# A change to a kernel

A Trainium2 kernel in raw Bass. Each change is traced through the code before it is run; then its result is given, and at the end why.

## The inputs

From the reference program:

~~~python
D_MODEL = 1024
BATCH = 1
SEQ = 512
DEPTH = 1
D_MIX = D_MODEL
N_GROUPS = 4
GROUP = D_MIX // N_GROUPS
HEAD_DIM = 64
LRU_BLOCKS = GROUP // HEAD_DIM
LRU_BLOCK_DIM = GROUP // LRU_BLOCKS
LRU_CONV = 4
LRU_C = 8.0
SC_CONV = 3
FOX_HEADS = GROUP // HEAD_DIM
NSA_HEADS = GROUP // HEAD_DIM
CMP_LEN = 32
CMP_STRIDE = 16
CMP_HIDDEN = 128
SLC_BLOCK = 64
SLC_TOPK = 16
WINDOW = 512
Q_BLOCK = 128
REL_BUCKETS = 32
REL_MAX_DIST = 128
D_FF = ((8 * D_MODEL // 3 + 255) // 256) * 256
NEG_INF = -1e30
BIG = 1e30
RMS_EPS = 1e-6
C_LRU_X = 0
C_LRU_G = C_LRU_X + GROUP
C_SC_B = C_LRU_G + GROUP
C_SC_C = C_SC_B + GROUP
C_SC_X = C_SC_C + GROUP
C_FOX_Q = C_SC_X + GROUP
C_FOX_K = C_FOX_Q + GROUP
C_FOX_V = C_FOX_K + GROUP
C_FOX_F = C_FOX_V + GROUP
C_NSA_Q = C_FOX_F + FOX_HEADS
C_NSA_KV = C_NSA_Q + GROUP
C_NSA_G = C_NSA_KV + 6 * HEAD_DIM
N_IN = C_NSA_G + 3 * NSA_HEADS
DEPTH_2 = 2
GRID_W = 64
CTX_LEN = 256
N_AB_LAYERS = (DEPTH_2 + 1) // 2
N_C_LAYERS = DEPTH_2 // 2
def setup_inputs(seed=0):
    out = dict(first_inputs(seed))
    for name, value in second_inputs(seed + 1).items():
        if name != "x":
            out[name + "_2"] = value
    return out
def setup_inputs(seed=0):
    import zlib
    import numpy as np
    out = dict(_drawn_inputs(seed))
    spreads = {}
    factors = {'lru_b_gates': 5.811,
     'fox_qk_norm': 3.736,
     'nsa_qk_norm': 3.867,
     'nsa_gate_bias': 8.0,
     'norm_ffn': 3.215,
     'norm1_g_2': 3.195,
     'rw_w2_2': 5.145,
     'rw_ln_w_2': 24.126,
     'rw_ln_b_2': 55.111,
     'mla_g_qa_2': 8.0,
     'mla_w_q_up_2': 2.976,
     'mla_g_kva_2': 6.112,
     'mla_g_q_2': 8.0,
     'mla_g_k_2': 8.0,
     'gqa_g_q_2': 8.0,
     'gqa_g_k_2': 8.0,
     'norm2_g_2': 3.938,
     'rw_k_k_2': 4.29,
     'router_b_2': 4.476}
    for name, (base, spread) in spreads.items():
        noise = np.random.default_rng([zlib.crc32(name.encode()), seed]).standard_normal(out[name].shape)
        drawn = base * np.exp(spread * noise) if base else spread * noise
        out[name] = jnp.asarray(drawn.astype(out[name].dtype))
    for name, factor in factors.items():
        out[name] = (out[name] * factor).astype(out[name].dtype)
    return out
~~~

## The kernel

This version passes the check below. Parts that the changes do not touch are left out, as marked.

~~~python
from contextlib import ExitStack, nullcontext
import numpy as np
import concourse.bass as bass
from concourse import mybir
P = 128
F32 = mybir.dt.float32
F32R = mybir.dt.float32r
U32 = mybir.dt.uint32
I32 = mybir.dt.int32
ALU = mybir.AluOpType
ACT = mybir.ActivationFunctionType
AX_X = mybir.AxisListType.X
D = 1024
KT = D // P
# ... lines 15 to 51 left out
        self.kern = k
# ... lines 53 to 67 left out
    def tensor(self, pe):
        pass
# ... lines 70 to 86 left out
    def n(self):
        return len(self.order)
    def take(self, n):
        first = self.n
        self.order += range(self.at, self.at + n)
        self.at += n
        return first
    def hold(self):
        first = self.n
        self.order += [None] * SLOTS
        return first
    def take_listed(self, entries, skip):
        first = self.n
        self.order += entries
        self.at += skip
        return first
def segments(tokens):
# ... lines 104 to 109 stand in the diff
        self.gain, self.ones, self.shift, self.parts = gain, ones, shift, parts
        self.first, self.end = segs[0][0], segs[-1][1]
        self.W = W = 256 if len(segs) == 2 else P
        self.blocks = [(a, a + W) for a in range(self.first, self.end, W)]
        self.runs = [(a, b, (a - self.first) // W, (b - a) // W) for a, b in segs]
        self.width = tiles // group * W
        self.squares = [self.count(f"norm_squares_{x}", n) for x, n in
                        (("act", tiles - len(self.by_vector)), ("dve", len(self.by_vector)))]
        self.sums, self.roots = self.count("norm_sums", 1), self.count("norm_roots", 1)
        self.inverses, self.spread = self.count("norm_inverses", 1), self.count("norm_spread", 1)
        self.scaled = self.count("norm_scaled", tiles)
        self.ready = self.count("norm_shifted", tiles) if shift is not None else self.scaled
        if parts is not None:
            self.rounded = self.count("operand_rounded", tiles)
    @property
    def by_vector(self):
        return [t for t in range(self.tiles) if t % 3 == 2]
    def sum_bank(self, j, g, n=1):
        return self.kern.ps[0][32 * j:32 * j + 32, g * self.W:(g + n) * self.W]
    def root(self, lo, hi):
        return self.kern.rstd[lo:hi, 0, 0:self.width]
    def tensor(self, pe):
        t_, ident = self.nc.tensor, self.kern.ident
        for t in range(self.tiles):
            s, base = self.squares[t in self.by_vector]
            pe.wait_ge(s, base + (self.by_vector.index(t) if t in self.by_vector else t - t // 3) + 1)
            for j, (a, b) in enumerate(self.blocks):
# ... lines 137 to 148 stand in the diff
            if t not in self.by_vector:
                s_.activation(self.dst[:, t, toks], self.src[:, t, toks], ACT.Square).then_inc(self.squares[0][0], 1)
        act.wait_ge(self.sums[0], self.sums[1] + 1)
        n = 32 * len(self.blocks)
        s_.activation(self.root(0, n), self.kern.ps[0][0:n, 0:self.width], ACT.Sqrt,
                      bias=self.kern.eps[0:n, 0:1]).then_inc(self.roots[0], 1)
        for t in range(self.tiles):
            if self.shift is not None:
                act.wait_ge(self.scaled[0], self.scaled[1] + t + 1)
                for a, b, _, _ in self.runs:
                    last = s_.activation(self.dst[:, t, a:b], self.dst[:, t, a:b], ACT.Identity, bias=self.shift(t, a))
                act.drain().then_inc(self.ready[0], 1)
            elif self.parts is not None:
                act.wait_ge(self.scaled[0], self.scaled[1] + t + 1)
            if self.parts is not None:
                s_.activation(self.parts[0][:, t, :], self.dst[:, t, toks], ACT.Copy).then_inc(self.rounded[0], 1)
    def rest(self, eng, me, t):
# ... lines 166 to 176 left out
        dve.wait_ge(self.spread[0], self.spread[1] + 1)
        for t in range(self.tiles):
            g = t // self.group
            for a, b, j, n in self.runs:
                shape = lambda x: x.rearrange("p (n w) -> p n w", n=n)
                v.scalar_tensor_tensor(out=shape(self.dst[:, t, a:b]), in0=shape(self.src[:, t, a:b]), scalar=self.gain(t, a),
                                       in1=self.kern.psum[:, 4 + j:4 + j + n, g * W:(g + 1) * W], op0=ALU.mult, op1=ALU.mult)
            dve.drain().then_inc(self.scaled[0], 1)
        if self.parts is not None:
            for t in range(self.REST_BY_POOL, self.tiles):
                self.rest(v, dve, t)
    def gpsimd(self, pool):
        if self.parts is not None:
            for t in range(self.REST_BY_POOL):
                self.rest(self.nc.gpsimd, pool, t)
class Split(Stage):
    def __init__(self, k, src, hi, lo, tiles=KT):
# ... lines 194 to 199 stand in the diff
    def vector(self, dve):
        for t in range(self.tiles):
            dve.wait_ge(self.rounded[0], self.rounded[1] + t + 1)
            self.nc.vector.tensor_tensor(out=self.lo[:, t, :], in0=self.src[:, t, :], in1=self.hi[:, t, :].bitcast(F32),
                                         op=ALU.subtract)
class Project(Stage):
    def __init__(self, k, src, segs, tiles, out, at, gate=None, heads=False):
        super().__init__(k)
        self.src, self.segs, self.tiles, self.out, self.gate, self.heads = src, segs, tiles, out, gate, heads
        self.items = -(-tiles // 2)
        self.first = k.ring.take(self.items)
        self.w_hi = k.part_r(at, 2, KT, P)
        k.tally.claim("weights_used", self.items)
        self.groups = [(t, s) for t in range(tiles) for s in segs]
        self.rounded, self.split = self.count("tile_rounded", tiles), self.count("tile_split", tiles)
        self.summed = self.count("tile_summed", len(self.groups))
        self.moved = [self.count(f"tile_moved_{e}", (len(self.groups) + 1 - e) // 2) for e in (0, 1)]
# ... lines 217 to 222 left out
    def tensor(self, pe):
        hi, lo = self.src
        for n, (t, (a, b)) in enumerate(self.groups):
            if n % len(self.segs) == 0:
                pe.wait_ge(self.split[0], self.split[1] + t + 1)
            if n >= 8:
                s, base = self.moved[n % 2]
                pe.wait_ge(s, base + (n - 8) // 2 + 1)
            w_hi, w_lo = self.w_hi[:, t % 2], self.tile_weights(self.kern.slots_r, t)
            passes = [(w, x, kt) for kt in range(KT) for w, x in ((w_hi, hi), (w_hi, lo), (w_lo, hi))]
            for i, (w, x, kt) in enumerate(passes):
                last = self.nc.tensor.matmul(self.bank(n), w[:, kt, :], x[:, kt, a:b], start=(i == 0),
                                             stop=(i == len(passes) - 1))
            last.then_inc(self.summed[0], 1)
            if n % len(self.segs) == len(self.segs) - 1 and (t % 2 or t == self.tiles - 1):
                pe.drain().then_inc(self.tally.sem("weights_used"), 1)
# ... lines 239 to 292 left out
    def tensor(self, pe):
        n = 0
        for i, cols in enumerate(self.cols):
            w = self.kern.slot_ready(pe, self.first + i).rearrange("p (k c) -> p k c", k=KT)
            for t in self.token_tiles:
                if n >= 4:
                    pe.wait_ge(self.moved[0], self.moved[1] + n - 3)
                for kt in range(KT):
                    last = self.nc.tensor.matmul(self.bank(n), self.src[:, kt, t * P:(t + 1) * P], w[:, kt, 0:cols],
                                                 start=(kt == 0), stop=(kt == KT - 1))
                last.then_inc(self.summed[0], 1)
                n += 1
            pe.drain().then_inc(self.tally.sem("weights_used"), 1)
# ... lines 306 to 337 left out
    def tensor(self, pe):
        nc, kern, ns = self.nc, self.kern, self.ns
        def body(i, chunks):
            units = [(c, s) for c in range(chunks) for s in range(ns)]
            def weights(item, **shape):
                pe.wait_ge(self.split[0], i * 6 + (self.split[1] + item - self.first + 1))
                return [w.rearrange("p (k c) -> p k c", **shape) for w in
                        (kern.w_hi[:, item % 3, :], kern.slots_r[:, item % SLOTS, :])]
            def products(bank, w, x, n):
                for k in range(n):
                    for j, (p, q) in enumerate(((0, 0), (0, 1), (1, 0))):
                        last = nc.tensor.matmul(bank, w(p, k), x(q, k), start=(k == j == 0), stop=(k == n - 1 and j == 2))
                return last
            def gate_up(v):
                c, s = units[v]
                a, b = self.segs[s]
                u = i * (2 * ns) + v
                for which in (0, 1):
                    w = weights(self.item(chunks, c, which), k=KT)
                    for ft in (0, 1):
                        if which == 0:
                            pe.wait_ge(self.raw[0], u * 2 + (self.raw[1] + ft - 1))
                        last = products(self.gu_bank(which, ft)[:, 0:b - a], lambda p, k: w[p][:, k, ft * P:(ft + 1) * P],
                                        lambda q, k: self.src[q][:, k, a:b], KT)
                        if which:
                            last.then_inc(self.gu[0], 1)
                if s == ns - 1:
                    pe.drain().then_inc(self.tally.sem("weights_used"), 2)
            def down(v):
                c, s = units[v]
                a, b = self.segs[s]
                u = i * (2 * ns) + v
                w = weights(self.item(chunks, c, 2), k=2)
                pe.wait_ge(self.hid[0], u * 2 + (self.hid[1] + 2))
                for n in range(KT):
                    pe.wait_ge(self.added[0], u * 8 + (self.added[1] + n - (1 if n < 2 else 2)))
                    products(kern.ps[5 + n % 3][:, 0:b - a], lambda p, k: w[p][:, k, n * P:(n + 1) * P],
                             lambda q, k: kern.hidden[q][:, v % 2, k, 0:b - a], 2).then_inc(self.down[0], 1)
                if s == ns - 1:
                    pe.drain().then_inc(self.tally.sem("weights_used"), 1)
            gate_up(0)
            for v in range(1, len(units)):
                gate_up(v)
                down(v - 1)
            down(len(units) - 1)
        self.turns(pe, body)
    def scalar(self, act):
        nc, kern, ns = self.nc, self.kern, self.ns
# ... lines 386 to 414 left out
        nc, kern, ns = self.nc, self.kern, self.ns
# ... lines 416 to 490 left out
class HeadNorm(Stage):
    def __init__(self, k, units, d, work, eps=None):
# ... lines 493 to 495 left out
        widths = sorted({x.shape[-1] for x, _ in units})
# ... lines 497 to 517 left out
        x = self.units[n][2]
        return self.squares[0:self.d, n % 4, 0:x.shape[-1]]
    def bank(self, n):
        return self.kern.ps[2 + n % 6]
    def scalar(self, act):
        nc, kern = self.nc, self.kern
        nc.scalar.activation(self.ident_r, kern.ident, ACT.Copy).then_inc(self.hot[0], 1)
        for g, w in enumerate(self.widths):
            for n, (ug, j, x, _) in enumerate(self.units):
                if ug == g and n % 2 == 0:
                    if n >= 4:
                        act.wait_ge(self.sum[0], self.sum[1] + n - 3)
                    nc.scalar.activation(self.square_of(n), x, ACT.Square).then_inc(self.sq[0][0], 1)
            act.wait_ge(self.sum[0], self.sum[1] + self.ends(g))
            nc.scalar.activation(self.root_of(g), kern.ps[g][:, 0:w], ACT.Sqrt, bias=self.eps[:, 0:1],
                                 scale=1.0 / self.d).then_inc(self.root[0], 1)
        for g, w in enumerate(self.widths):
            act.wait_ge(self.inv[0], self.inv[1] + g + 1)
# ... lines 536 to 541 stand in the diff
            w, last = self.widths[g], len(self.groups[g]) - 1
# ... lines 543 to 548 stand in the diff
            if j == 0:
                pe.wait_ge(self.lo[0], self.lo[1] + g + 1)
            if n >= 6:
                pe.wait_ge(self.done[0], self.done[1] + n - 5)
            w, r = self.widths[g], self.row(j)
            hot = self.ident_r[:, r:r + 1].broadcast_to([P, P])
            for part in (0, 1):
# ... lines 556 to 561 stand in the diff
            if n % 2:
                if n >= 4:
                    dve.wait_ge(self.sum[0], self.sum[1] + n - 3)
                v.tensor_tensor(out=self.square_of(n), in0=x, in1=x, op=ALU.mult).then_inc(self.sq[1][0], 1)
        for g, w in enumerate(self.widths):
            dve.wait_ge(self.root[0], self.root[1] + g + 1)
            v.reciprocal(self.root_of(g), self.root_of(g)).then_inc(self.inv[0], 1)
            dve.drain()
            dve.wait_ge(self.hi[0], self.hi[1] + g + 1)
            v.tensor_tensor(out=self.parts[:, g, 1, 0:w], in0=self.root_of(g), in1=self.parts[:, g, 0, 0:w].bitcast(F32),
                            op=ALU.subtract).then_inc(self.lo[0], 1)
        for n, (g, j, x, gain) in enumerate(self.units):
            dve.wait_ge(self.spread[0], self.spread[1] + n + 1)
            v.scalar_tensor_tensor(out=x, in0=x, scalar=gain, in1=self.bank(n)[0:d, 0:self.widths[g]], op0=ALU.mult,
                                   op1=ALU.mult).then_inc(self.done[0], 1)
class HeadNormOne(Stage):
    def __init__(self, k, units, ones, d, eps=None):
        super().__init__(k)
# ... lines 580 to 587 left out
        nc, kern, d = self.nc, self.kern, self.d
# ... lines 589 to 602 left out
    def tensor(self, pe):
        kern, d = self.kern, self.d
        for n, (x, _) in enumerate(self.units):
            w = x.shape[-1]
            pe.wait_ge(self.sq[0], self.sq[1] + n + 1)
            if n >= 4:
                pe.wait_ge(self.root[0], self.root[1] + n - 3)
            self.nc.tensor.matmul(kern.ps[n % 4][0:d, 0:w], self.ones, kern.scratch[0:d, n % 2, 0:w],
                                  start=True, stop=True).then_inc(self.sum[0], 1)
    def vector(self, dve):
        kern, d = self.kern, self.d
        for n, (x, gain) in enumerate(self.units):
            r = kern.scratch[0:d, 2 + n % 2, 0:x.shape[-1]]
            dve.wait_ge(self.root[0], self.root[1] + n + 1)
            self.nc.vector.reciprocal(r, r)
            dve.drain()
            self.nc.vector.scalar_tensor_tensor(out=x, in0=x, scalar=gain, in1=r, op0=ALU.mult,
                                                op1=ALU.mult).then_inc(self.done[0], 1)
class Rope(Stage):
    def __init__(self, k, units, rot_t, cos, sin, d):
        super().__init__(k)
        self.units, self.rot_t, self.cos, self.sin, self.d = units, rot_t, cos, sin, d
        self.rot = self.count("rope_rotated", len(units))
        self.scaled = self.count("rope_scaled", len(units))
        self.done = self.count("rope_done", len(units))
# ... lines 628 to 638 stand in the diff
                pool.wait_ge(self.done[0], self.done[1] + n - 3)
            self.nc.gpsimd.tensor_tensor(out=self.straight(n), in0=x, in1=self.cos, op=ALU.mult).then_inc(self.scaled[0], 1)
    def vector(self, dve):
        v, d = self.nc.vector, self.d
        def rotated(n):
            dve.wait_ge(self.rot[0], self.rot[1] + n + 1)
            t = self.kern.ps[n % 4][0:d, :]
            v.tensor_tensor(out=t, in0=t, in1=self.sin, op=ALU.mult)
            dve.drain()
        rotated(0)
        for n, x in enumerate(self.units):
            if n + 1 < len(self.units):
                rotated(n + 1)
            dve.wait_ge(self.scaled[0], self.scaled[1] + n + 1)
            v.tensor_tensor(out=x, in0=self.straight(n), in1=self.kern.ps[n % 4][0:d, :], op=ALU.add).then_inc(self.done[0], 1)
class Attention(Stage):
    def __init__(self, k, d, keys, kv_heads, per_kv, q_tiles, q, key, value, out, bias=None, factor=None, add=False, ada=None, ada_at=0):
# ... lines 656 to 672 left out
    def tensor(self, pe):
        nc, kern = self.nc, self.kern
        pt = kern.psum[:, 4:6, :].rearrange("p a b -> p (a b)")
        def scores(hk, u, par):
            pe.wait_ge(self.staged[0], u + (self.staged[1] + 1))
            s = self.s_psum(par)
            for a in range(0, self.keys, 512):
                b = min(a + 512, self.keys)
                last = nc.tensor.matmul(s[:, a:b], kern.q_stage[0:self.d, par, :], self.key(hk, a, b),
                                        start=True, stop=True)
            last.then_inc(self.scores[0], 1)
        def turn(hk, ahead):
            for v, (h, t, u, par) in enumerate(self.units(hk)):
                pe.wait_ge(self.exped[0], u + (self.exped[1] + 1))
                pe.wait_ge(self.copied[0], u + self.copied[1])
                for i, n in self.kts:
                    last = nc.tensor.transpose(pt[0:n, i * P:i * P + P], self.probs[:, par, i * P:i * P + n],
                                               kern.ident)
                last.then_inc(self.turned[0], 1)
                if ahead or v + 2 < self.per:
                    scores(hk + (v + 2) // self.per, u + 2, par)
                if self.ada is not None:
                    self.ada.products(pe, self.ada_at + u)
                    if self.ada_at + u:
                        self.ada.turn(pe, self.ada_at + u - 1)
                    if self.ada_at + u == self.ada.n - 1:
                        self.ada.turn(pe, self.ada_at + u)
                pe.wait_ge(self.copied[0], u + (self.copied[1] + 1))
                pe.wait_ge(self.outed[0], u + (self.outed[1] - 1))
                for i, n in self.kts:
                    last = nc.tensor.matmul(kern.ps[6 + par][:, 0:HD], self.probs_t[0:n, par, i * P:(i + 1) * P],
                                            self.value(i, n, hk), start=(i == 0), stop=(i == len(self.kts) - 1))
                last.then_inc(self.pv[0], 1)
        scores(0, 0, 0)
        scores(0, 1, 1)
        if self.ada is not None:
            for hk in range(self.hk):
                turn(hk, hk < self.hk - 1)
            return
        with pe.Fori(0, self.hk - 1) as hk:
            turn(hk, True)
        turn(self.hk - 1, False)
# ... lines 715 to 720 left out
        nc, kern = self.nc, self.kern
# ... lines 722 to 750 left out
        nc, kern = self.nc, self.kern
# ... lines 752 to 796 left out
class PairAttention(Stage):
# ... lines 798 to 814 left out
    def score_bank(self, u):
        groups, keys, _ = self.units[u]
# ... lines 817 to 824 left out
    def tensor(self, pe):
        t_, kern, U = self.nc.tensor, self.kern, len(self.units)
        def scores(u):
            pe.wait_ge(self.staged[0], self.staged[1] + self.needs(u))
            groups, keys, _ = self.units[u]
# ... lines 830 to 835 left out
        def turn(u):
# ... lines 837 to 841 left out
            for i in self.key_tiles(u):
                last = t_.transpose(self.turned_bank(u)[:, i * P:(i + 1) * P], self.probs[:, u % 2, i * P:(i + 1) * P], kern.ident)
# ... lines 844 to 863 left out
        t_.transpose(kern.ps[0][0:U, 0:P], self.sums, kern.ident).then_inc(self.inv_turned[0], 1)
        pe.wait_ge(self.inv_moved[0], self.inv_moved[1] + 1)
        pe.wait_ge(self.outed[0], self.outed[1] + U // 2)
        for g, (pairs, _) in enumerate(self.groups):
            for i, p in enumerate(pairs):
                for e in (0, 1):
                    hot = kern.ident[0:U, 2 * p + e:2 * p + e + 1].broadcast_to([U, 64])
# ... lines 871 to 876 left out
    def scalar(self, act):
        s_, U = self.nc.scalar, len(self.units)
        def exponentials(u):
# ... lines 880 to 882 left out
            groups, keys, _ = self.units[u]
# ... lines 884 to 899 left out
        v, kern, U = self.nc.vector, self.kern, len(self.units)
# ... lines 901 to 922 left out
class Turn(Stage):
# ... lines 924 to 928 left out
    def tensor(self, pe):
        for n, (blocks, _) in enumerate(self.groups):
            if n >= 4:
                pe.wait_ge(self.moved[0], self.moved[1] + n - 3)
            for i, x in enumerate(blocks):
                last = self.nc.tensor.transpose(self.kern.ps[n % 4][:, i * P:(i + 1) * P], x, self.kern.ident)
            last.then_inc(self.turned[0], 1)
# ... lines 936 to 1006 left out
    def tensor(self, pe):
        pe.wait_ge(self.v[0], self.v[1] + 1)
        for n in range(4):
            last = self.nc.tensor.matmul(self.kern.ps[n][:, :], self.kern.const("lru_wg", n * P, P),
                                         self.xc[:, n % 2, :], start=True, stop=True)
        last.then_inc(self.p[0], 1)
# ... lines 1013 to 1033 left out
class FoxRows(Stage):
# ... lines 1035 to 1038 left out
    def tensor(self, pe):
        for t in range(SEQ // P):
            last = self.nc.tensor.transpose(self.kern.ps[0][0:4, t * P:(t + 1) * P], self.toks[:, t, 396:400],
                                            self.kern.ident)
        last.then_inc(self.turned[0], 1)
    def scalar(self, act):
        act.wait_ge(self.turned[0], self.turned[1] + 1)
        self.nc.scalar.activation(self.rows, self.kern.ps[0][0:4, :], ACT.Copy)
class Scale(Stage):
    def __init__(self, k, items):
        super().__init__(k)
        self.items = items
    def vector(self, dve):
        for dst, src, factor in self.items:
            self.nc.vector.tensor_scalar(dst, src, factor, None, ALU.mult)
class FoxGates(Stage):
    def __init__(self, k, f, q_rows, k_rows, work):
        super().__init__(k)
        self.f, self.q_rows, self.k_rows = f, q_rows, k_rows
        self.x, self.e, self.c = (work[0:4, n * SEQ:(n + 1) * SEQ] for n in range(3))
        self.one = work[0:4, 3 * SEQ:4 * SEQ]
# ... lines 1060 to 1065 stand in the diff
        v.tensor_scalar(self.f, self.f, self.kern.const("fox_fb", 0)[0:4, :], None, ALU.add)
        dve.drain()
        v.tensor_scalar(self.x, self.f, -1.0, None, ALU.mult)
        dve.drain()
        v.tensor_tensor(out=self.x, in0=self.x, in1=self.f, op=ALU.max)
        v.tensor_scalar(self.f, self.f, 0.0, None, ALU.min)
        dve.drain().then_inc(self.v[0], 1)
        dve.wait_ge(self.a[0], self.a[1] + 1)
        v.tensor_tensor(out=self.f, in0=self.f, in1=self.e, op=ALU.subtract)
        dve.drain()
        v.tensor_tensor_scan(self.c, self.one, self.f, 0.0, ALU.mult, ALU.add)
        dve.drain()
        v.tensor_scalar(self.x, self.c, -1.0, None, ALU.mult)
        dve.drain().then_inc(self.v[0], 1)
    def scalar(self, act):
        s = self.nc.scalar
        act.wait_ge(self.v[0], self.v[1] + 1)
        s.activation(self.e, self.x, ACT.Exp, scale=-1.0)
# ... lines 1084 to 1092 left out
class Compress(Stage):
    def __init__(self, k, xk, xv, w1, w2, pos, kc, vc, work):
        super().__init__(k)
        self.x, self.w1, self.w2, self.pos, self.kc, self.vc = (xk, xv), w1, w2, pos, kc, vc
        n = CMP_LEN * 32
        self.blocks = [work[j * HD:(j + 1) * HD, 0:n].rearrange("p (l n) -> p l n", n=32) for j in (0, 1)]
        self.hid = [work[:, n + j * 32:n + (j + 1) * 32] for j in (0, 1)]
        self.v = self.count("compress_blocks", 2)
        self.p = self.count("compress_summed", 4)
        self.a = self.count("compress_hidden", 2)
    def vector(self, dve):
        v = self.nc.vector
        for j in (0, 1):
            for l in range(CMP_LEN):
                x = self.x[j][:, l:l + CMP_STRIDE * (N_CMP - 1) + 1:CMP_STRIDE]
                last = v.tensor_scalar(self.blocks[j][:, l, 0:N_CMP], x, self.pos[:, j * CMP_LEN + l:j * CMP_LEN + l + 1],
                                       None, ALU.add)
            last.then_inc(self.v[0], 1)
        dve.wait_ge(self.p[0], self.p[1] + 4)
        v.tensor_copy(self.kc, self.kern.ps[2][0:HD, 0:N_CMP])
# ... lines 1113 to 1123 stand in the diff
                 stop=True).then_inc(self.p[0], 1)
        pe.wait_ge(self.a[0], self.a[1] + 2)
        t.matmul(self.kern.ps[3][0:N_CMP, 0:HD], self.hid[1][:, 0:N_CMP], self.w2[:, 1, :], start=True,
                 stop=True).then_inc(self.p[0], 1)
    def scalar(self, act):
        for j in (0, 1):
            act.wait_ge(self.p[0], self.p[1] + j + 1)
            self.nc.scalar.activation(self.hid[j][:, 0:N_CMP], self.kern.ps[j][:, 0:N_CMP],
                                      ACT.Gelu_apprx_tanh).then_inc(self.a[0], 1)
class NsaGates(Stage):
    def __init__(self, k, gates):
        super().__init__(k)
        self.gates = gates
        self.v = self.count("nsa_biased", 1)
        self.a = self.count("nsa_gates", 1)
    def vector(self, dve):
        for t in range(SEQ // P):
            last = self.nc.vector.tensor_tensor(out=self.gates[:, t, :], in0=self.gates[:, t, :],
# ... lines 1142 to 1151 left out
        self.kern, self.nc, self.tally = k, k.nc, k.tally
# ... lines 1153 to 1220 left out
class LocalProject(Stage):
# ... lines 1222 to 1229 left out
    def tensor(self, pe):
        for n, (pairs, _) in enumerate(self.groups):
            if n >= 8:
                s, base = self.moved[n % 2]
                pe.wait_ge(s, base + (n - 8) // 2 + 1)
            for i, (w, x) in enumerate(pairs):
                last = self.nc.tensor.matmul(self.bank(n), w, x, start=(i == 0), stop=(i == len(pairs) - 1))
            last.then_inc(self.summed[0], 1)
# ... lines 1238 to 1253 left out
        self.p, self.tiles, self.mu, self.tmp, self.tanh, self.sigm = p, tiles, mu, tmp, tanh, sigm
# ... lines 1255 to 1272 left out
class WkvPrep(Stage):
# ... lines 1274 to 1279 left out
        self.sigmoids = self.count("wkv_sigmoids", n)
        self.squares = self.count("norm_squares_act", 4)
        self.sums = self.count("norm_sums", 1)
        self.roots = self.count("norm_roots", 1)
        self.inverses = self.count("norm_inverses", 1)
        self.spread = self.count("head_spread", 8)
        self.normed = self.count("head_normed", 8)
        self.first = k.ring.hold()
        k.tally.claim("weights_used", SLOTS)
    SEGS = ((0, CTX), (CTX, ALLTOK))
    def bank(self, i):
        a, b = self.SEGS[self.items[i][3]]
        return self.kern.ps[i % 4][:, 0:b - a]
    def sum_bank(self, s):
        a, b = self.SEGS[s]
        return self.kern.ps[4 + s][0:32, 0:b - a]
    def spread_bank(self, i):
        a, b = self.SEGS[i % 2]
# ... lines 1298 to 1303 stand in the diff
                last = t.matmul(self.sum_bank(s), w.head_rows[:, c * 32:(c + 1) * 32], w.sq[:, c, a:b], start=(c == 0),
                                stop=(c == 3))
        last.then_inc(self.sums[0], 1)
        for i, (kind, c, d, s) in enumerate(self.items):
            if i >= 4:
                pe.wait_ge(self.sigmoids[0], self.sigmoids[1] + i - 3)
            a, b = self.SEGS[s]
            lora, x = ((w.w2, w.w1), (w.a2, w.a1))[kind]
            t.matmul(self.bank(i), lora[64 * d:64 * d + 64, c * P:(c + 1) * P], x[64 * d:64 * d + 64, a:b], start=True,
                     stop=True).then_inc(self.logits[0], 1)
            if i == 7:
# ... lines 1315 to 1320 stand in the diff
        a, b = self.SEGS[j % 2]
        self.nc.tensor.matmul(self.spread_bank(j), self.w.head_spread[0:32, j // 2 * P:(j // 2 + 1) * P],
                              self.w.root[0:32, a:b], start=True, stop=True).then_inc(self.spread[0], 1)
    def scalar(self, act):
        s_, w = self.nc.scalar, self.w
        for c in range(4):
            s_.activation(w.sq[:, c, :], w.k[:, c, :], ACT.Square, scale=w.csts[:, c * 8 + 4:c * 8 + 5]).then_inc(
                self.squares[0], 1)
        act.wait_ge(self.sums[0], self.sums[1] + 1)
        for s, (a, b) in enumerate(self.SEGS):
            last = s_.activation(w.root[0:32, a:b], self.sum_bank(s), ACT.Sqrt, bias=w.tiny[0:32, :])
        last.then_inc(self.roots[0], 1)
        for slot in range(SLOTS):
            self.kern.slot_ready(act, self.first + slot)
        for i, (kind, c, d, s) in enumerate(self.items):
            act.wait_ge(self.logits[0], self.logits[1] + i + 1)
            a, b = self.SEGS[s]
# ... lines 1338 to 1367 left out
class Wkv(Stage):
# ... lines 1369 to 1418 left out
    def tensor(self, pe):
        t, w, psum = self.nc.tensor, self.w, self.kern.psum
        ident = self.kern.ident
        corners = ((0, 0), (1, 1), (0, 1), (1, 0))
        def step(n):
# ... lines 1424 to 1442 left out
            for bank, x in ((7, w.vc), (4, w.bt), (5, w.kt)):
                for c in range(4):
                    last = t.transpose(psum[:, bank, c * P:(c + 1) * P], x[:, c * P:(c + 1) * P], ident)
# ... lines 1446 to 1533 left out
        s, w, psum = self.nc.scalar, self.w, self.kern.psum
# ... lines 1535 to 1686 left out
class RwkvOut(Stage):
# ... lines 1688 to 1694 left out
        self.sums = self.count("norm_sums", n)
        self.squares = self.count("norm_squares_dve", n)
        self.variances = self.count("variance_sums", n)
        self.roots = self.count("norm_roots", n)
    def parts(self, n):
        c, (a, b) = self.units[n]
        return c, b - a, [x[:, c, a:b] for x in (self.y, self.ks, self.r, self.v_, self.g)] + [self.tmp[:, n % 2, 0:b - a]]
    def bank(self, n, i):
        return self.kern.ps[n % 2 * 3 + i][:, 0:self.parts(n)[1]]
    def tensor(self, pe):
        t = self.nc.tensor
        def variance(n):
            pe.wait_ge(self.squares[0], self.squares[1] + n + 1)
            t.matmul(self.bank(n, 2), self.mean_ones, self.parts(n)[2][5], start=True,
                     stop=True).then_inc(self.variances[0], 1)
        for n in range(len(self.units)):
            _, _, (y, ks, r, v, g, tmp) = self.parts(n)
# ... lines 1712 to 1719 stand in the diff
            act.wait_ge(self.variances[0], self.variances[1] + n + 1)
            self.nc.scalar.activation(self.parts(n)[2][5], self.bank(n, 2), ACT.Sqrt,
                                      bias=self.eps).then_inc(self.roots[0], 1)
    def vector(self, dve):
        e = self.nc.vector
        def keys(n):
            c, _, (y, ks, r, v, g, tmp) = self.parts(n)
            e.scalar_tensor_tensor(out=ks, in0=ks, scalar=self.vecs[:, 8 + c:9 + c], in1=r, op0=ALU.mult, op1=ALU.mult)
            dve.drain().then_inc(self.keys[0], 1)
        def centre(n):
            c, _, (y, ks, r, v, g, tmp) = self.parts(n)
            dve.wait_ge(self.sums[0], self.sums[1] + n + 1)
            e.tensor_tensor(out=y, in0=y, in1=self.bank(n, 0), op=ALU.subtract)
            e.tensor_tensor(out=ks, in0=v, in1=self.bank(n, 1), op=ALU.mult)
            dve.drain()
            e.tensor_tensor(out=tmp, in0=y, in1=y, op=ALU.mult)
            dve.drain().then_inc(self.squares[0], 1)
        def finish(n):
            c, _, (y, ks, r, v, g, tmp) = self.parts(n)
# ... lines 1739 to 1761 left out
class MoeViews:
    CONSTS = (("upper", P), ("ones", P), ("lanes", P), ("before4", 16), ("before16", 256), ("thresholds", 5), ("jump0", 16),
              ("first_slot", 16), ("tile_slot", 27), ("overflow_no", 11), ("token_6", 12), ("token_4", 8))
    def __init__(self, k, n):
        self.n, self.over = n, 2 * n - 1
        self.tiles = N_EXP + self.over
# ... lines 1768 to 1772 left out
        width = sum(c for _, c in self.CONSTS)
        self.consts = k.part(20608, width)
        at, view = 0, {}
        for name, cols in self.CONSTS:
            view[name] = self.consts[:, at:at + cols]
# ... lines 1778 to 1786 left out
class MoeFront(Stage):
    def __init__(self, k, h, parts, dst, segs, gate, tiles, rw, rb, m):
        super().__init__(k)
        self.h, self.tiles, self.rw, self.rb, self.m = h, tiles, rw, rb, m
# ... lines 1791 to 1829 left out
        self.q, self.pos, self.both = take(e), take(e), take(2 * e)
# ... lines 1831 to 1842 left out
    def tensor(self, pe):
        t, kern, n, m, W = self.nc.tensor, self.kern, self.n, self.m, self.W
# ... lines 1845 to 1852 left out
        def token_scores():
            pe.wait_ge(self.copied[0], self.copied[1] + 1)
            for i in range(n):
                last = t.transpose(kern.ps[5][:, i * N_EXP:(i + 1) * N_EXP], self.turned_scores[:, i * P:(i + 1) * P],
                                   kern.ident[0:N_EXP, 0:N_EXP])
            last.then_inc(self.turned[0], 1)
        def row_tile(i):
# ... lines 1860 to 1862 left out
            for kt in range(KT):
                last = t.transpose(self.row_banks(i)[kt // 4][:, kt % 4 * P:(kt % 4 + 1) * P],
                                   self.h[:, kt, tile * P:(tile + 1) * P], kern.ident)
# ... lines 1866 to 1936 left out
        s_, kern, n, W = self.nc.scalar, self.kern, self.n, self.W
# ... lines 1938 to 1975 left out
        v, n, m, ps = self.nc.vector, self.n, self.m, self.kern.ps
# ... lines 1977 to 2050 left out
        before = self.gt[:, 0:256].rearrange("p (a b) -> p a b", a=N_EXP)
# ... lines 2052 to 2112 left out
class SparseExperts(Stage):
# ... lines 2114 to 2148 left out
    def tensor(self, pe):
        nc, kern, T = self.nc, self.kern, self.T
        ps = kern.ps
        def tokens(t):
# ... lines 2153 to 2157 left out
            for kt in range(KT):
                last = nc.tensor.transpose(ps[2 + kt // 4][:, kt % 4 * P:(kt % 4 + 1) * P],
                                           self.tok[:, t % 3, kt * P:(kt + 1) * P], kern.ident)
# ... lines 2161 to 2174 left out
        def hidden(t):
# ... lines 2176 to 2178 left out
            for j in (0, 1):
                last = nc.tensor.transpose(ps[4][:, j * P:(j + 1) * P], self.h[:, t % 2, j * P:(j + 1) * P], kern.ident)
# ... lines 2181 to 2202 left out
        nc, ps, T = self.nc, self.kern.ps, self.T
# ... lines 2204 to 2234 left out
        nc, ps, T = self.nc, self.kern.ps, self.T
# ... lines 2236 to 2287 left out
class Combine(Stage):
    def __init__(self, k, m, tiles, dst, gate):
        super().__init__(k)
        self.m, self.tiles, self.dst, self.gate, self.n = m, tiles, dst, gate, len(tiles)
# ... lines 2292 to 2331 left out
    def tensor(self, pe):
        for u in range(self.n // 2):
            if u >= 2:
                pe.wait_ge(self.added[0], self.added[1] + u - 1)
            for half in (0, 1):
                i = 2 * u + half
                pe.wait_ge(self.joined[0], self.joined[1] + i + 1)
                for kt in range(KT):
                    last = self.nc.tensor.transpose(self.bank(u, kt)[:, half * P:(half + 1) * P],
                                                    self.rows[:, 0, i, kt * P:(kt + 1) * P], self.kern.ident)
            last.then_inc(self.turned[0], 1)
ARENA = 24000
class Kernel:
    def __init__(self, nc, ctx, A):
# ... lines 2346 to 2352 left out
        self.psum = ctx.enter_context(nc.psum_tensor("psum", [P, 8, 512], F32))
        self.ps = [self.psum[:, i, :] for i in range(8)]
# ... lines 2355 to 2359 left out
        self.x_t = sb("x_t", [P, KT, ALLTOK])
        self.h_t, self.h_r = sb_twice("h_t", [P, KT, ALLTOK])
        self.consts = sb("consts", [P, A["consts"].shape[1]])
        self.arena, self.arena_r = sb_twice("arena", [P, ARENA])
        self.rstd = sb("rstd", [P, 4, 512])
        self.scratch = self.rstd
        self.small = sb("small", [P, 24])
        self.mod_all = sb("mod_all", [P, 256])
        self.h_flat = self.h_t[:, :, :].rearrange("p a b -> p (a b)")
        self.stat = sb("stat", [P, 16])
        self.row_max, self.neg_max = self.stat[:, 0:2], self.stat[:, 2:4]
        self.row_sum, self.row_inv = self.stat[:, 4:6], self.stat[:, 6:8]
        self.q_stage = sb("q_stage", [P, 2, P])
        self.ada_rows = self.h_t[:, 0:2, 0:256]
        self.c_pad = self.h_t[:, 2, 0:256].rearrange("p (k c) -> p k c", k=KT)
        self.cond, self.cond_sig = self.h_t[:, 3, 0:16], self.h_t[:, 3, 16:32]
        c = self.const
        self.ident, self.eps, self.one = c("ident", 0, P), c("eps", 0), c("one", 0)
# ... lines 2378 to 2383 stand in the diff
        pe.wait_ge(self.tally.sem(f"slot_{item % SLOTS}_loaded"), turn * 16 + 16 * (item // SLOTS + 1))
        return self.slot(item)
    def part_r(self, at, *dims):
        return self.part(at, *dims, arena=self.arena_r)
    def part(self, at, *dims, parts=P, arena=None):
        n = int(np.prod(dims))
        assert at + n <= ARENA, (at, dims)
        v = (self.arena if arena is None else arena)[0:parts, at:at + n]
        if len(dims) == 1:
            return v
        names = "abc"[:len(dims)]
        return v.rearrange(f"p ({' '.join(names)}) -> p {' '.join(names)}", **{x: d for x, d in zip(names[1:], dims[1:])})
    def attention_buffers(self, at, keys):
        self.biased = self.part(at, 2, keys)
        self.probs = self.part(at + 2 * keys, 2, keys)
        self.probs_t = self.part(at + 4 * keys, 2, max(keys, P))
        return at + 4 * keys + 2 * max(keys, P)
    def block_one(self):
# ... lines 2402 to 2405 left out
        FromHbm(self, [(self.consts[:, :], A["consts"]), (x[:, :, lat], A["x"]), (self.cond, A["c"])])
# ... lines 2407 to 2482 left out
    def block_two(self):
# ... lines 2484 to 2548 left out
        w.strict, w.incl, w.first_low, w.first_up, w.eye = (const(CHUNK) for _ in range(5))
# ... lines 2550 to 2558 left out
        w.en, w.bt, w.kt, w.vc, w.kd, w.s = (take(512) for _ in range(6))
        rows_at = at[0]
        w.br, w.kr, w.vr = (take(512) for _ in range(3))
# ... lines 2562 to 2615 left out
    def moe(self, segs, gain, shift, gate, layer):
# ... lines 2617 to 2621 left out
        tiles = list(range(segs[0][0] // P, ALLTOK // P))
# ... lines 2623 to 2625 left out
        self.stages[-1].beside([(m.consts, self.A["moe_consts"])])
# ... lines 2627 to 2635 left out
def build(nc, A, out):
    with ExitStack() as ctx:
# ... lines 2638 to 2649 left out
        def _(sp):
# ... lines 2651 to 2674 left out
        def _(pe):
# ... lines 2676 to 2680 left out
        def _(act):
# ... lines 2682 to 2686 left out
        def _(dve):
# ... lines 2688 to 2692 left out
        def _(pool):
# ... lines 2694 to 2701 left out
def fmaj(v, tiles=None):
# ... lines 2703 to 2756 left out
def host_block_one(i):
# ... lines 2758 to 2776 left out
    consts = [
        ("ident", np.eye(P)), ("eps", np.full((P, 1), EPS)), ("one", np.ones((P, 1))),
# ... lines 2779 to 2810 left out
    return items, consts, extra
# ... lines 2812 to 2830 left out
def host_block_two(i):
# ... lines 2832 to 2854 left out
    consts = [
# ... lines 2856 to 2894 left out
    return items, consts, extra
def kernel(**inputs):
# ... lines 2897 to 2900 left out
    arrays = {"weights": np.concatenate(items1 + items2), "consts": pack_consts(consts1 + consts2), **extra1, **extra2}
# ... lines 2902 to 2914 left out
~~~

## The check

Each version is built for the chip and then run in the instruction-level simulator with its race detector on. The run must end, and the outputs must be finite and agree with the reference within bounds. A version can fail by a data race, a semaphore race, a deadlock, NaN or inf, wrong values, a read of memory that it has not written, or a refusal by the build. The simulator fills memory that was never written with NaN and refuses most reads of bytes that still belong to an earlier tile. The race detector takes semaphore waits and drains, with what follows from them, as order. Queue order serves between TensorE's matmuls and transposes, except in the row-tile case below; on another engine it does not order a compute instruction's write after an earlier compute instruction's read, whatever the distance. It also counts as data races, when nothing orders them, two engines on one PSUM bank and 32-partition quadrant, reads included; two matmuls from different row tiles of one tiling mode into one bank and quadrant; and two Pool instructions in which different Q7 cores both read or both write the same 16 partitions, the cores being counted from each operand's start partition. A wait on an engine's compute instruction covers its earlier compute instructions. Most reads of SBUF or PSUM bytes last written under another tensor's name are refused, padding included.

## Change 1, to the kernel above

~~~diff
--- before.py
+++ after.py
@@ -104,6 +104,7 @@
     return [(0, CTX), (CTX, ALLTOK)] if tokens == ALLTOK else [(CTX, ALLTOK)]
 class Norm(Stage):
     REST_BY_POOL = 5
+    WARM_ROOT, WARM_END = 8, 20
     def __init__(self, k, src, dst, tiles, group, segs, gain, ones, shift=None, parts=None):
         super().__init__(k)
         self.src, self.dst, self.tiles, self.group = src, dst, tiles, group
@@ -137,12 +138,14 @@
                 last = t_.matmul(self.sum_bank(j, t // self.group), self.ones[:, 0:32], self.dst[:, t, a:b],
                                  start=(t % self.group == 0), stop=(t % self.group == self.group - 1))
         pe.drain().then_inc(self.sums[0], 1)
+        self.kern.warm(self.kern.ps[1], self.WARM_ROOT)
         pe.wait_ge(self.inverses[0], self.inverses[1] + 1)
         for j in range(len(self.blocks)):
             rows = slice(32 * j, 32 * j + 32)
             t_.matmul(self.kern.ps[4 + j][:, 0:self.width], ident[rows, 32 * j:32 * j + 1].broadcast_to([32, P]),
                       self.root(32 * j, 32 * j + 32), start=True, stop=True)
         pe.drain().then_inc(self.spread[0], 1)
+        self.kern.warm(self.kern.ps[1], self.WARM_END if self.tiles == KT else 0)
     def scalar(self, act):
         s_, toks = self.nc.scalar, slice(self.first, self.end)
         for t in range(self.tiles):
@@ -194,6 +197,8 @@
         super().__init__(k)
         self.src, self.hi, self.lo, self.tiles = src, hi, lo, tiles
         self.rounded = self.count("operand_rounded", tiles)
+    def tensor(self, pe):
+        self.kern.warm(self.kern.ps[7], 16)
     def scalar(self, act):
         for t in range(self.tiles):
             self.nc.scalar.activation(self.hi[:, t, :], self.src[:, t, :], ACT.Copy).then_inc(self.rounded[0], 1)
@@ -536,6 +541,7 @@
             nc.scalar.activation(self.parts[:, g, 0, 0:w], self.root_of(g), ACT.Copy).then_inc(self.hi[0], 1)
     def tensor(self, pe):
         kern, d = self.kern, self.d
+        kern.warm(kern.ps[7], 4)
         for n, (g, j, x, _) in enumerate(self.units):
             s, base = self.sq[n % 2]
             pe.wait_ge(s, base + n // 2 + 1)
@@ -543,6 +549,8 @@
             r, at = j // 4, 32 * (j % 4)
             self.nc.tensor.matmul(kern.ps[g][at:at + 32, 0:w], kern.const("one_of_63", 31 - r, 32)[0:d, :],
                                   self.square_of(n), start=(r == 0), stop=(j + 4 > last)).then_inc(self.sum[0], 1)
+            kern.warm(kern.ps[7], 1)
+        kern.warm(kern.ps[7], 16)
         for n, (g, j, x, _) in enumerate(self.units):
             if n == 0:
                 pe.wait_ge(self.hot[0], self.hot[1] + 1)
@@ -556,6 +564,7 @@
                 last = self.nc.tensor.matmul(self.bank(n)[:, 0:w], hot, self.parts[:, g, part, 0:w], start=(part == 0),
                                              stop=(part == 1))
             last.then_inc(self.spread[0], 1)
+        kern.warm(kern.ps[0], 12)
     def vector(self, dve):
         v, kern, d = self.nc.vector, self.kern, self.d
         for n, (g, j, x, _) in enumerate(self.units):
@@ -628,11 +637,13 @@
     def straight(self, n):
         return self.kern.scratch[0:self.d, n % 4, :]
     def tensor(self, pe):
+        self.kern.warm(self.kern.ps[7], 4)
         for n, x in enumerate(self.units):
             if n >= 4:
                 pe.wait_ge(self.done[0], self.done[1] + n - 3)
             self.nc.tensor.matmul(self.kern.ps[n % 4][0:self.d, :], self.rot_t, x, start=True,
                                   stop=True).then_inc(self.rot[0], 1)
+            self.kern.warm(self.kern.ps[7], 1)
     def gpsimd(self, pool):
         for n, x in enumerate(self.units):
             if n >= 4:
@@ -1060,6 +1071,8 @@
         self.v = self.count("fox_vector", 2)
         self.a = self.count("fox_scalar", 1)
         self.stored = self.count("fox_rows_stored", 64)
+    def tensor(self, pe):
+        self.kern.warm(self.kern.ps[7], 20)
     def vector(self, dve):
         v = self.nc.vector
         v.memset(self.one, 1.0)
@@ -1113,11 +1126,14 @@
         v.tensor_copy(self.vc, self.kern.ps[3][0:N_CMP, 0:HD])
     def tensor(self, pe):
         t = self.nc.tensor
+        self.kern.warm(self.kern.ps[7], 16)
         for j in (0, 1):
             pe.wait_ge(self.v[0], self.v[1] + j + 1)
             for l in range(CMP_LEN):
                 last = t.matmul(self.kern.ps[j][:, 0:N_CMP], self.w1[j][:, l, :], self.blocks[j][:, l, 0:N_CMP],
                                 start=(l == 0), stop=(l == CMP_LEN - 1))
+                if l % 8 == 7:
+                    self.kern.warm(self.kern.ps[7], 2)
             last.then_inc(self.p[0], 1)
         pe.wait_ge(self.a[0], self.a[1] + 1)
         t.matmul(self.kern.ps[2][0:HD, 0:N_CMP], self.w2[:, 0, :], self.hid[0][:, 0:N_CMP], start=True,
@@ -1298,6 +1314,7 @@
         return self.kern.ps[6 + i % 2][:, 0:b - a]
     def tensor(self, pe):
         t, w = self.nc.tensor, self.w
+        self.kern.warm(self.kern.ps[7], 8)
         for c in range(4):
             pe.wait_ge(self.squares[0], self.squares[1] + c + 1)
             for s, (a, b) in enumerate(self.SEGS):
@@ -1315,6 +1332,7 @@
                 pe.wait_ge(self.inverses[0], self.inverses[1] + 1)
             if 7 <= i <= 28 and i % 3 == 1:
                 self.spread_one(pe, i // 3 - 2)
+            self.kern.warm(self.kern.ps[7 if i < 7 else 5], 1)
     def spread_one(self, pe, j):
         if j >= 2:
             pe.wait_ge(self.normed[0], self.normed[1] + j - 1)
@@ -1712,8 +1730,10 @@
             pe.wait_ge(self.keys[0], self.keys[1] + n + 1)
             t.matmul(self.bank(n, 0), self.mean_ones, y, start=True, stop=True)
             t.matmul(self.bank(n, 1), self.sum_ones, ks, start=True, stop=True).then_inc(self.sums[0], 1)
+            self.kern.warm(self.kern.ps[7], 4)
             if n:
                 variance(n - 1)
+                self.kern.warm(self.kern.ps[7], 4)
         variance(len(self.units) - 1)
     def scalar(self, act):
         for n in range(len(self.units)):
@@ -2378,6 +2398,9 @@
     def const(self, name, at, n=1):
         off = CONST_AT[name]
         return self.consts[:, off + at:off + at + n]
+    def warm(self, bank, n):
+        for _ in range(n):
+            self.nc.tensor.matmul(bank[:, 0:P], self.ident, self.consts[:, 0:P], start=True, stop=True)
     def slot(self, item):
         return self.slots[:, item % SLOTS, :]
     def slot_ready(self, pe, item, turn=0):
~~~

### Trace

1. Hunks in order.
- `Norm` gains `WARM_ROOT, WARM_END = 8, 20`. Its `tensor` adds 8 dummy matmuls into `ps[1]` after the `sums` drain, and 20 (or 0) into `ps[1]` after the `spread` drain.
- `Split` gains a `tensor`: 16 into `ps[7]`.
- `HeadNorm`: 4 into `ps[7]`, one per unit, 16 more, then 12 into `ps[0]` at the end.
- `Rope`: 4, plus one per unit, into `ps[7]`.
- `FoxGates` gains a `tensor`: 20 into `ps[7]`.
- `Compress`: 16, then 2 every eighth `l`, into `ps[7]`.
- `WkvPrep`: 8 into `ps[7]`, then one per item into `ps[7 if i < 7 else 5]`.
- `RwkvOut`: 4 and 4 into `ps[7]`.
- `Kernel.warm`: `matmul(bank[:, 0:P], self.ident, self.consts[:, 0:P], start=True, stop=True)`. No semaphore is touched anywhere.

2. Legality of the helper. The output is 128 partitions by 128 fp32 columns, 512 bytes inside one 2 KiB bank. `ident` is `c("ident", 0, P)`, a [128,128] fp32 view of `consts`. The moving operand is [128,128] fp32 from the same SBUF tensor, so K is 128 on both. Both start at partition 0. TensorE reads SBUF and writes PSUM, as it must. `nc` is reachable, since `k.nc` is used by passing stages.

3. Who writes those operand bytes? `FromHbm(self, [(self.consts[:, :], A["consts"]), ...])` loads the entire tensor under that very name at the start of `block_one`. The host's first const is `("ident", np.eye(P))`. The dummy results are read by nobody, so their values would matter only if they landed on live data. No printed later line writes `consts`; the `moe_consts` load goes to `m.consts`, in the arena.

4. Are stages separated by order on all engines? The new `Split.tensor` and `FoxGates.tensor` write `ps[7]` with no wait, and could hit a reader in the preceding stage. The builder's block lines are left out. Printed stages give the evidence: `FoxRows.tensor` transposes `self.toks` into `ps[0]` with no wait at all, `Rope.tensor` reads `x` for n = 0..3 unwaited, and `WkvPrep.scalar` reads `w.k` unwaited. Those need an order at stage entry. The base class has `def tensor(self, pe): pass`, so an idle TensorE is one of the uniform methods. The way the entry order is built for a stage with no TensorE work is not visible; that remains a residual doubt.

5. `Norm`, `ps[1]`. The sums go to `ps[0]` through `sum_bank`, and ACT reads `self.kern.ps[0][0:n, 0:self.width]`. With two segments W = 256 and 768 tokens give 3 blocks, banks 4, 5, 6. With one segment W = 128 and 512 tokens give 4 blocks, banks 4 to 7. DVE reads `psum[:, 4 + j:4 + j + n]`. The Pool half only works on the rounded parts, and Pool cannot use PSUM. Bank 1 has no other user while either batch runs. The `sums` increment sits on a drain issued before the dummies, so the count and what it covers are unchanged; likewise `spread`.

6. `HeadNorm`, first phase. Accumulation into `ps[g][at:at + 32]` stays open across units, with the `start` on r = 0 only. Would a dummy with `start=True` clear those bits? The Trainium skill's PSUM page says the clearing covers the output's own 2 KiB bank in the written quadrants. The dummy's bank is 7 and g indexes the few widths. The following spread phase would use bank 7 itself at n = 5, `2 + n % 6`. The partial sums survive.

7. `HeadNorm`, second phase and tail. Unit n = 5 writes bank 7 by TensorE after all dummies there; both are full 128-row matmuls, so queue order serves. DVE reads bank 7 only after `spread` reaches n + 1 = 6. No dummy goes to bank 7 after that; the tail uses `ps[0]`. Can ACT still be reading `ps[0]` in the Sqrt? TensorE waits `lo` for every group at j = 0; `lo` follows DVE's wait on `root`, whose increment is on that Sqrt. Banks 2 to 7 alone are read by the final multiply. `ps[0]` is therefore free on every path.

8. `Rope`. Units use `ps[n % 4]`, banks 0 to 3. DVE writes and reads the same four; Pool reads `x` and writes scratch. Bank 7 stands alone. A dummy after unit n carries no increment, and `rot` is attached to the real matmul.

9. `Compress`. `last = t.matmul(...)` at l = 31 is followed by two dummies, and then `last.then_inc(self.p[0], 1)`. Does the increment move to a dummy? `warm` has its own scope and does not rebind `last`, so it stays on the l = 31 matmul, which is the true end of the group. For j = 0 the dummies fall after l = 7, 15, 23 and 31 in bank 7, while the open group is in bank 0 and then bank 1. The later users are banks 2 and 3. Attaching an increment to an instruction after later ones have been emitted is a method on the returned object; nothing printed forbids it.

10. `FoxGates` and `Split`. The printed DVE and ACT work is on SBUF rows, `self.f`, `self.x`, `self.e`, `self.hi` and `self.lo`. No PSUM operand appears in the visible lines, so bank 7 has no companion inside those stages. The next stage's first bank 7 access by another engine is behind the order of step 4.

11. `WkvPrep`, by hand. Sums go to banks 4 and 5, logits to `i % 4`, spreads to `6 + j % 2`.
- i = 0..6: the dummies hit bank 7. The first spread is at i = 7 (j = 0, bank 6); j = 1 comes at i = 10 to bank 7. DVE cannot read bank 7 before that spread's increment.
- i = 7: `pe.wait_ge(self.inverses[0], ...)` precedes the dummy, which now hits bank 5. ACT's Sqrt reads `sum_bank(1)`, bank 5. `last.then_inc(self.roots[0], 1)` is on that s = 1 read, and the inverse must follow `roots`. Bank 5 is released exactly when the expression switches.
- i = 28 and the last items: the spreads stay in 6 and 7, the dummies in 5, with no meeting.

12. Row tiles in the same stage. The i = 6 dummy writes bank 7 with K = 128; the j = 1 spread writes it with K = 32, `root[0:32]`. The check objects to different row tiles of one tiling mode. A full-array matmul and a 32-row one are different modes, and both cover row group 0. Logit matmuls with K = 64 at rows 0 or 64 use banks 0 to 3, never 5 or 7. The rule is not met.

13. `RwkvOut`. `bank(n, i)` is `n % 2 * 3 + i`, banks 0 to 5. ACT and DVE read those only. Dummies are in 7, and each carries no count. The added matmuls delay `variance(n - 1)` without closing any cycle, because none waits.

14. Weighing. No semaphore total changes, no new wait exists, so a deadlock has no source. Values cannot change, since every dummy bank is dead when written. The riskiest access is the `WkvPrep` dummy into bank 5 beside ACT's Sqrt, closed by the `inverses` wait at i = 7; next is the unwaited bank 7 in the two stages that had no TensorE work, resting on stage order shown only indirectly. The forecast is a pass.

Verdict before the run: it passes the check (chance of passing: 88 in 100).

### Result

The version passed the check. It also gave the right result on a Trainium2 chip.

## Why change 1 passed

A near version failed with a data race:

~~~text
PsumBankConflict: PSUM bank conflict (core 0): DVE READ(psum) and the earlier PE WRITE(psum) both use PSUM bank 7, partitions 0-31, and nothing orders them: the earlier instruction is PE instruction #49 and engine DVE is only synchronized with PE instructions through #44.
Prior Instruction I-1231 :  PE Matmult out=[dt.float32@psum_set+3584:[[4096, 128], [1, 128]]] in=[dt.float32@consts_set:[[1950, 128], [1, 128]], dt.float32@consts_set:[[1950, 128], [1, 128]]] start_tensor_calc=True stop_tensor_calc=True tile_size=(128, 128) tile_position=(0, 0) 
[cut]
~~~

From that version to this one:

~~~diff
--- before.py
+++ after.py
@@ -139,5 +139,5 @@
                                  start=(t % self.group == 0), stop=(t % self.group == self.group - 1))
         pe.drain().then_inc(self.sums[0], 1)
-        self.kern.warm(self.kern.ps[7], self.WARM_ROOT)
+        self.kern.warm(self.kern.ps[1], self.WARM_ROOT)
         pe.wait_ge(self.inverses[0], self.inverses[1] + 1)
         for j in range(len(self.blocks)):
@@ -146,5 +146,5 @@
                       self.root(32 * j, 32 * j + 32), start=True, stop=True)
         pe.drain().then_inc(self.spread[0], 1)
-        self.kern.warm(self.kern.ps[7], self.WARM_END if self.tiles == KT else 0)
+        self.kern.warm(self.kern.ps[1], self.WARM_END if self.tiles == KT else 0)
     def scalar(self, act):
         s_, toks = self.nc.scalar, slice(self.first, self.end)
~~~

The easiest place to break is the end of `Norm.tensor`. `pe.drain().then_inc(self.spread[0], 1)` releases DVE, and the `WARM_END` matmuls are issued after it, so nothing orders them against DVE's reads of `psum[:, 4 + j:4 + j + n, ...]`. With one segment `W` is 128; 512 tokens give four blocks and DVE reads banks 4 to 7. With two segments `W` is 256 and three blocks use banks 4 to 6. The passing version puts these dummies in `self.kern.ps[1]`, which neither the sums (bank 0) nor the spread uses.

The near version used `ps[7]` in both calls. Its message names a PE write to `psum_set+3584`, which is 7 × 512 and so bank 7, with both operands from `consts_set`, against a DVE read; DVE is synchronized only through PE #44 and the write is #49. The `WARM_ROOT` dummies precede the `spread` drain and are covered by DVE's wait on it, so the pair is likely a `WARM_END` dummy and the gain multiply of a one-segment `Norm`.

The deciding rule is stated by the check and the message: two engines on one PSUM bank and quadrant need an order. The skill's PSUM page makes the same overlap a real hardware error.

The trace in hindsight. The forecast was right. Step 5 decided it: it found banks 4 to 7 for one segment and bank 1 free, though it did not say that the dummies after `spread` are unordered with DVE. The near run shows the tightest margin in `Norm`'s tail, a place step 14 does not name.

Steps 4 and 10 rested on left-out lines for the order at stage entry; the pass settles that for `Split` and `FoxGates` in the simulator, and the chip gave the right result. Step 11 took "the inverse must follow `roots`" from an unprinted vector method; the pass agrees with it.

To carry over. When unsynchronized filler matmuls are added after the increment that releases a PSUM reader, list every bank that reader touches for each segment layout, and check that the filler bank is outside all of them.
